# A change to a kernel

A Trainium2 kernel in raw Bass. Each change is traced through the code before it is run; then its result is given, and at the end why.

## The inputs

From the reference program:

~~~python
D_MODEL = 1024
BATCH = 1
SEQ = 256
DEPTH = 2
HEAD_DIM = 64
MIX_WIDTH = 768
MEM_HEADS = 4
MEM_WIDTH = MEM_HEADS * HEAD_DIM
N_MEM = 256
A_Q_HEADS = MIX_WIDTH // HEAD_DIM
A_KV_HEADS = 4
A_GROUP = A_Q_HEADS // A_KV_HEADS
WINDOW = 128
BLOCK = 128
B_HEADS = MIX_WIDTH // (2 * HEAD_DIM)
B_VDIM = 2 * HEAD_DIM
Q_BLOCK = 128
D_FF = 3584
N_EXPERTS = 8
TOP_K = 2
MOE_BLOCK = 128
EPS = 1e-6
NEG_INF = -1e30
N_EVEN = (DEPTH + 1) // 2
N_ODD = DEPTH // 2
A_QW = A_Q_HEADS * HEAD_DIM
A_KVW = A_KV_HEADS * HEAD_DIM
A_IN = A_QW + 2 * A_KVW + MEM_WIDTH
B_IN = 3 * MIX_WIDTH + MEM_WIDTH
OUT_IN = MIX_WIDTH + MEM_WIDTH
kernel_name = 'hybrid_swa_diffattn_memory_moe_encoder'
_drawn_inputs = setup_inputs
def setup_inputs(seed: int = 0) -> dict:
    key = jax.random.key(seed)
    ks = jax.random.split(key, 20)
    f32 = jnp.float32
    def w(k, shape, fan_in):
        return jax.random.normal(k, shape, f32) * fan_in ** -0.5
    x = jax.random.normal(ks[0], (BATCH, SEQ, D_MODEL), f32)
    mem = jax.random.normal(ks[1], (BATCH, N_MEM, D_MODEL), f32)
    norm_g = 1.0 + 0.05 * jax.random.normal(ks[2], (DEPTH, 4, D_MODEL), f32)
    mem_norm_g = 1.0 + 0.05 * jax.random.normal(ks[3], (D_MODEL,), f32)
    w_mem_kv = w(ks[4], (D_MODEL, 2 * MEM_WIDTH), D_MODEL)
    a_w_in = w(ks[5], (N_EVEN, D_MODEL, A_IN), D_MODEL)
    a_sink = 0.5 * jax.random.normal(ks[6], (N_EVEN, A_Q_HEADS), f32)
    a_w_out = w(ks[7], (N_EVEN, OUT_IN, D_MODEL), OUT_IN)
    b_w_in = w(ks[8], (N_ODD, D_MODEL, B_IN), D_MODEL)
    b_lambda = 0.1 * jax.random.normal(ks[9], (N_ODD, 4, HEAD_DIM), f32)
    b_subln_g = 1.0 + 0.05 * jax.random.normal(ks[10], (N_ODD, B_VDIM), f32)
    b_w_out = w(ks[11], (N_ODD, OUT_IN, D_MODEL), OUT_IN)
    ffn_w_gate = w(ks[12], (N_EVEN, D_MODEL, D_FF), D_MODEL)
    ffn_w_up = w(ks[13], (N_EVEN, D_MODEL, D_FF), D_MODEL)
    ffn_w_down = w(ks[14], (N_EVEN, D_FF, D_MODEL), D_FF)
    moe_w_router = w(ks[15], (N_ODD, D_MODEL, N_EXPERTS), D_MODEL)
    moe_w_gate = w(ks[16], (N_ODD, N_EXPERTS, D_MODEL, D_FF), D_MODEL)
    moe_w_up = w(ks[17], (N_ODD, N_EXPERTS, D_MODEL, D_FF), D_MODEL)
    moe_w_down = w(ks[18], (N_ODD, N_EXPERTS, D_FF, D_MODEL), D_FF)
    return {'x': x, 'mem': mem, 'norm_g': norm_g, 'mem_norm_g': mem_norm_g, 'w_mem_kv': w_mem_kv,
            'a_w_in': a_w_in, 'a_sink': a_sink, 'a_w_out': a_w_out,
            'b_w_in': b_w_in, 'b_lambda': b_lambda, 'b_subln_g': b_subln_g, 'b_w_out': b_w_out,
            'ffn_w_gate': ffn_w_gate, 'ffn_w_up': ffn_w_up, 'ffn_w_down': ffn_w_down,
            'moe_w_router': moe_w_router, 'moe_w_gate': moe_w_gate, 'moe_w_up': moe_w_up, 'moe_w_down': moe_w_down}
def setup_inputs(seed=0):
    import zlib
    import numpy as np
    out = dict(_drawn_inputs(seed))
    spreads = {}
    factors = {}
    for name, (base, spread) in spreads.items():
        noise = np.random.default_rng([zlib.crc32(name.encode()), seed]).standard_normal(out[name].shape)
        drawn = base * np.exp(spread * noise) if base else spread * noise
        out[name] = jnp.asarray(drawn.astype(out[name].dtype))
    for name, factor in factors.items():
        out[name] = (out[name] * factor).astype(out[name].dtype)
    return out
~~~

## The kernel

This version passes the check below. Parts that the changes do not touch are left out, as marked.

~~~python
import math
from contextlib import ExitStack
import concourse.bass as bass
from concourse import mybir
F32 = mybir.dt.float32
F32R = mybir.dt.float32r
I32 = mybir.dt.int32
ACT = mybir.ActivationFunctionType
ALU = mybir.AluOpType
AX = mybir.AxisListType.X
P = 128
D = 1024
# ... lines 13 to 22 left out
DFF = 3584
FCH = 512
NCH = DFF // FCH
# ... lines 26 to 28 left out
CAP = P
ROUNDS = T // CAP
# ... lines 31 to 36 left out
FFN_H = 14
B_SLAB = 7 + 3 * NCH
MOE_H = 2 * (B_SLAB + 7)
EARLY_H = MOE_H + RAW_SLOTS
ROUND_H = 6 * NCH * NE
# ... lines 42 to 65 left out
def build_encoder(nc, x, mem, norm_g, mem_norm_g, w_mem_kv, a_w_in, a_sink, a_w_out, b_w_in, b_lambda,
                  b_subln_g, b_w_out, ffn_gate, ffn_up, ffn_down, router, moe_gate, moe_up, moe_down, out):
    ctx = ExitStack()
    with ctx:
        def sb(name, shape, dt=F32):
            return ctx.enter_context(nc.sbuf_tensor(name, shape, dt))
        def sem(name):
            return ctx.enter_context(nc.semaphore(name))
# ... lines 74 to 85 left out
        before = sb("before", [P, P])
# ... lines 87 to 112 left out
                if len(shape) == 2:
                    v = v.rearrange("p (a b) -> p a b", a=shape[0])
                elif len(shape) == 3:
                    v = v.rearrange("p (a b c) -> p a b c", a=shape[0], b=shape[1])
                return v
        carve = Carve()
        qT = carve(6, T)
        kT = carve(6, T)
        vv = carve(TT, MIX)
        qmT = carve(2, T)
        s_buf = carve(2, TT, T)
        p_buf = carve(PR, TT, T)
        pT = carve(2, TT, T)
        o_raw = carve(6, T)
        sub_r = carve(T)[0:B_HEADS, :]
        sq = carve(2, T)
        lam_in = carve(4, HEAD)
        dist_w = carve(TT, T)
        dist = carve(TT, T)
        mkT = carve(2, T)
        mv = carve(TT, MEMW)
        junk = arena[:, 0:TT * D].rearrange("p (t d) -> p t d", t=TT)
        mem_sb = arena[:, 8192:8192 + TT * D].rearrange("p (t d) -> p t d", t=TT)
        carve = Carve()
        hid = carve(TT, FCH)
        sil = carve(TT, FCH)
        y = carve(TT, D)
        pick = hid[:, 1, 0:TT * P].rearrange("p (t c) -> p t c", t=TT)
        ye_hi, ye_lo = act_hi[:, :, P:2 * P], act_lo[:, :, P:2 * P]
        early = carve(EARLY, 4, 512)
        ss = small[:, 0:2]
        ss4 = small[:, 44:48].rearrange("p (a b) -> p a b", a=2)
        ms = small[:, 2:4]
        root = small[:, 4:6]
        rstd = small[:, 6:8]
        mx, neg, den, e_sink, inv, tot, inv_l = (per_group[:, i, :, :] for i in range(7))
        lam_s = small[:, 32:34]
        lam_e = small[:, 34:36]
        neg_lam = small[:, 36:37]
        sub_gs = small[:, 37:38]
        over_f = small[:, 42:43]
        lg = [rt[:, i, :].rearrange("p (t e) -> p t e", t=TT) for i in range(16)]
        (logit, rev, eq1, mask1, logit2, eq2, mask2, gates, chosen, pos, r_tmp, r_tmp2) = lg[:12]
        m1, m2, r1, r2, m_d, m_e, g1, g2 = (rt[:, 12 + i // 4, (i % 4) * 4:(i % 4) * 4 + TT] for i in range(8))
        m_den = rt[:, 14, 0:TT]
        counts = rt[:, 15, 0:NE]
        bank = [ctx.enter_context(nc.psum_tensor(f"bank{i}", [P, 512], F32)) for i in range(8)]
        landed = [sem(f"landed{i}") for i in range(RAW_SLOTS)]
        early_in = [sem(f"early_in{i}") for i in range(EARLY)]
        cut_hi = sem("cut_hi")
        cut_lo = sem("cut_lo")
        w_used = sem("w_used")
        x_in, mem_in, gains_in, consts_in = sem("x_in"), sem("mem_in"), sem("gains_in"), sem("consts_in")
        cell_set = sem("cell_set")
        g_in = [sem("g_in0"), sem("g_in1")]
        pool_step, consts = sem("pool_step"), sem("consts")
        dve_step = sem("dve_step")
        act_step = sem("act_step")
        g_turned = sem("g_turned")
        squares, mean_sq, rooted = sem("squares"), sem("mean_sq"), sem("rooted")
        normed, turned, act_hi_done, act_done = sem("normed"), sem("turned"), sem("act_hi_done"), sem("act_done")
        evac_act, evac_dve = sem("evac_act"), sem("evac_dve")
        res_done = sem("res_done")
        k_swapped = sem("k_swapped")
        scored, neg_max, exped, inverted = sem("scored"), sem("neg_max"), sem("exped"), sem("inverted")
        scaled0, scaled1, combined = sem("scaled0"), sem("scaled1"), sem("combined")
        prob_turned, probT, pv_done = sem("prob_turned"), sem("probT"), sem("pv_done")
        blk_hi, blk_done, sq_summed = sem("blk_hi"), sem("blk_done"), sem("sq_summed")
        sub_ms, sub_root, sub_spread = sem("sub_ms"), sem("sub_root"), sem("sub_spread")
        sub_y, sub_hi, sub_lo = sem("sub_y"), sem("sub_hi"), sem("sub_lo")
        out_sq = sem("out_sq")
        lam_red, lam_exp = sem("lam_red"), sem("lam_exp")
        silu_done, hid_done = sem("silu_done"), sem("hid_done")
        hid_turned, at_hi_done, at_done = sem("hid_turned"), sem("at_hi_done"), sem("at_done")
        last_hi, last_at = sem("last_hi"), sem("last_at")
        down_ps, y_added = sem("down_ps"), sem("y_added")
        logits_sb = sem("logits_sb")
        logits_ps, gap, gap_exp, chosen_done = sem("logits_ps"), sem("gap"), sem("gap_exp"), sem("chosen_done")
        pos_ps, routed = sem("pos_ps"), sem("routed")
        picked, gathered, xe_hi, xe_done = sem("picked"), sem("gathered"), sem("xe_hi"), sem("xe_done")
# ... lines 193 to 199 stand in the diff
        def t_job(c0, dst):
            return ("T", c0, dst)
        def r_jobs(c0, w, dst):
            return [("R", c0, w, t, dst(t)) for t in range(TT)]
        slabs = {}
        slabs[0] = (w_mem_kv, 0, 512, [t_job(i * P, mkT[:, i, :]) for i in range(2)]
                    + r_jobs(256, 256, lambda t: mv[:, t, :]))
        slabs[1] = (a_w_in[0], MIX, 512, [t_job(i * P, kT[:, i, :]) for i in range(2)]
                    + r_jobs(256, 256, lambda t: vv[:, t, 0:256]))
        for s in range(2):
            slabs[2 + s] = (a_w_in[0], 384 * s, 384, [t_job(i * P, qT[:, 3 * s + i, :]) for i in range(3)])
        slabs[4] = (a_w_in[0], MIX + 512, 256, [t_job(i * P, qmT[:, i, :]) for i in range(2)])
        for s in range(2):
            slabs[5 + s] = (a_w_out[0], 512 * s, 512, r_jobs(0, 512, lambda t, s=s: tok[:, t, 512 * s:512 * s + 512]))
            slabs[B_SLAB + 5 + s] = (b_w_out[0], 512 * s, 512,
                                     r_jobs(0, 512, lambda t, s=s: tok[:, t, 512 * s:512 * s + 512]))
        for s in range(3):
            blocks = [4 * s + i for i in range(4)]
            slabs[B_SLAB + s] = (b_w_in[0], 512 * s, 512,
                                 [t_job(i * P, (qT[:, b, :] if b < 6 else kT[:, b - 6, :]))
                                  for i, b in enumerate(blocks)])
        slabs[B_SLAB + 3] = (b_w_in[0], 2 * MIX, 512, r_jobs(0, 512, lambda t: vv[:, t, 0:512]))
        slabs[B_SLAB + 4] = (b_w_in[0], 2 * MIX + 512, 512, r_jobs(0, 256, lambda t: vv[:, t, 512:768])
                             + [t_job(256 + i * P, qmT[:, i, :]) for i in range(2)])
        TURNS = {s: n for n, s in enumerate(sorted(slabs))}
        A_PROJ, A_OUT = [1, 2, 3, 4], [5, 6]
        def first_bank(s):
            return 4 * ((TURNS[s] + (s in A_OUT)) % 2)
        B_PROJ, B_OUT = list(range(B_SLAB, B_SLAB + 5)), [B_SLAB + 5, B_SLAB + 6]
        def raw_at(c, turns=0):
            if isinstance(turns, int) and EARLY_H <= c + 6 * turns < EARLY_H + EARLY:
                i = c + 6 * turns - EARLY_H
                return early[:, i, :, :], early_in[i], 16
            if (c + 6 * turns >= EARLY_H + EARLY) if isinstance(turns, int) else (c >= MOE_H - 2):
                c -= EARLY
            slot = c % RAW_SLOTS
            return raw[:, slot, :, :], landed[slot], 16 * (c // RAW_SLOTS + 1) + 16 * turns
        def spread_bank(i):
            return (bank[7], score_bank(len(GROUPS) - 3), score_bank(len(GROUPS) - 2))[i]
        LAST_BANKS = [(1, 3), (0, 2)]
        def turn_bank(k, c):
            return bank[(0 if k == B_N else 4) + c // 2]
        def score_bank(g):
            return bank[(2, 3, 6)[(g - PHASES[g >= PHASES[1][0]][0]) % 3]]
        block = ctx.enter_context(nc.Block())
        @block.sync
        def _(sp):
            def load(h, c, src, view=None, moe=False):
                if moe and isinstance(h, int) and EARLY_H <= h < EARLY_H + EARLY:
                    i = h - EARLY_H
                    sp.wait_ge(sub_lo, B_HEADS // 2)
                    dst, here = early[:, i, :, :], early_in[i]
                else:
                    behind = moe and not (isinstance(h, int) and h < EARLY_H)
                    slot = (c - (EARLY if behind else 0)) % RAW_SLOTS
                    if not isinstance(h, int) or h >= RAW_SLOTS:
                        first = behind and isinstance(h, int) and h < EARLY_H + EARLY + RAW_SLOTS
                        sp.wait_ge(cut_lo, h - (RAW_SLOTS - 1) - (EARLY if first else 0))
                    dst, here = raw[:, slot, :, :], landed[slot]
                if view is None:
                    dst = dst.rearrange("p a n -> p (a n)").rearrange("p (q n) -> p q n", q=2)
                else:
                    dst = dst[:, :, 0:view]
                sp.dma_start(dst, src).then_inc(here, 16)
            def load_cols(h, c, w, c0, width):
                v = w.rearrange("(k p) f -> p k f", p=P)
                for i in range(2):
                    load(h + i, c + i, v[:, 4 * i:4 * i + 4, c0:c0 + width], width)
            def load_chunk(h, c, w, j, moe=False, halves=range(2)):
                v = w.rearrange("(k p) (j f) -> j p k f", p=P, f=FCH)[j]
                for i in halves:
                    load(h + i, c + i, v[:, 4 * i:4 * i + 4, :], FCH, moe)
            def load_down(h, c, w, j, moe=False):
                v = w.rearrange("(j q p) n -> j p q n", q=FT, p=P)[j]
                for i in range(2):
                    load(h + i, c + i, v[:, 2 * i:2 * i + 2, :], None, moe)
            def load_slab(s):
                w, c0, width, _ = slabs[s]
                load_cols(2 * s, 2 * s, w, c0, width)
            sp.dma_start(g_rows[0:8, :], mem_norm_g.rearrange("(c p) -> c p", p=P)).then_inc(gains_in, 16)
# ... lines 280 to 287 left out
            load_chunk(FFN_H, FFN_H, ffn_gate[0], 0)
            load_chunk(FFN_H + 2, FFN_H + 2, ffn_up[0], 0)
            with sp.Fori(1, NCH) as j:
                c = FFN_H - 2
# ... lines 292 to 294 left out
            load_down(FFN_H + 40, FFN_H + 40, ffn_down[0], NCH - 1)
            for s in B_PROJ + B_OUT:
                load_slab(s)
            def load_experts(base):
# ... lines 299 to 319 left out
                with sp.Fori(4, NCH) as j:
                    chunk(c + 6 * j, 0, j, 0, j - 1)
                with sp.Fori(1, NE) as e:
                    chunk(c + 42 * e, e, 0, e - 1, NCH - 1)
                    with sp.Fori(1, NCH) as j:
                        chunk(c + 42 * e + 6 * j, e, j, e, j - 1)
                load_down(c + ROUND_H, c + ROUND_H, moe_down[0, NE - 1], NCH - 1, True)
# ... lines 327 to 329 left out
            with sp.If(over > CAP):
# ... lines 331 to 336 left out
        def _(pool):
# ... lines 338 to 386 left out
            for t in range(TT):
                nc.gpsimd.tensor_tensor(tok[:, t, :], tok[:, t, :], g_row[:, 1, :], ALU.mult).then_inc(rows_done, 1)
        @block.scalar
        def _(act):
            def cut(h, width=512):
                src, here, n = raw_at(h)
                ring = h % CUT_SLOTS
                act.wait_ge(here, n)
                if h >= CUT_SLOTS:
                    act.wait_ge(w_used, h - (CUT_SLOTS - 1))
                nc.scalar.activation(w_hi[:, ring, :, 0:width], src[:, :, 0:width],
                                     ACT.Copy).then_inc(cut_hi, 1)
# ... lines 399 to 409 left out
            def cut_next(s):
                for h in (2 * s + 2, 2 * s + 3):
                    cut(h, width_of(h))
# ... lines 413 to 506 left out
            def first_chunk(c, n, tiles):
                cut(c + 3)
                silu(n, tiles, c)
                cut(c + 4)
                cut(c + 5)
# ... lines 512 to 542 left out
            cut(0, width_of(0))
            act.wait_ge(g_turned, 2)
            turn_rows(0, MEM_N)
            cut(1, width_of(1))
# ... lines 547 to 571 left out
            cut(FFN_H + 2)
            first_chunk(FFN_H, 0, TT)
            with act.Fori(1, NCH - 1) as j:
                chunk(FFN_H - 2, j, j, TT)
            chunk(FFN_H - 2, NCH - 1, NCH - 1, TT, last_cut=False)
            act.wait_ge(hid_turned, NCH)
            act.wait_ge(down_ps, 3 * (NCH - 2) + 2)
            hi_of_hidden(0, 0).then_inc(last_hi, 1)
            cut(FFN_H + 41)
            act.wait_ge(w_used, FFN_H + 40)
            hi_of_hidden(1, 1).then_inc(at_hi_done, 1)
            load_table(ACT.Sqrt)
            cut(FFN_H + 42)
            act.wait_ge(y_added, 4 * NCH - 1)
            squares_of(y, 0)
            cut(FFN_H + 43)
            root_of(0, 1)
            act.wait_ge(y_added, 4 * NCH + 1)
# ... lines 590 to 613 left out
            cut(MOE_H + 2)
# ... lines 615 to 633 left out
            def experts(r):
                c = MOE_H + r * ROUND_H
                n0 = NCH + r * NCH * NE
# ... lines 637 to 640 left out
                def rest(e):
                    chunk(c + 6, 7 * e, n0 + 7 * e + 1, 1)
                    with act.Fori(2, NCH - 1) as j:
# ... lines 644 to 656 left out
                hidden_hi(n0 + NE * NCH - 1, 1, 1)
                cut(c + ROUND_H + 1)
# ... lines 659 to 662 left out
            with act.If(over > CAP):
                for h in range(3):
                    cut(MOE_H + ROUND_H + h)
                experts(1)
            load_table(ACT.Sqrt)
            act.wait_ge(y_final, 1)
            norm(y)
        @block.vector
        def _(dve):
            steps = [0]
            squares_seen = [0]
            def chained(ins):
                steps[0] += 1
                ins.then_inc(dve_step, 1)
                dve.wait_ge(dve_step, steps[0])
            def cut(c, turns=0, width=512):
                ring = c % CUT_SLOTS
                dve.wait_ge(cut_hi, c + 1 + 6 * turns)
                nc.vector.tensor_tensor(w_lo[:, ring, :, 0:width], raw_at(c, turns)[0][:, :, 0:width],
                                        w_hi[:, ring, :, 0:width].bitcast(F32), ALU.subtract).then_inc(cut_lo, 1)
            def width_of(h):
                return slabs[h // 2][2] if h // 2 in slabs else 512
            def cut_next(s):
                for h in (2 * s + 2, 2 * s + 3):
                    cut(h, 0, width_of(h))
# ... lines 688 to 695 left out
            def mean_of(t0, t1):
                nc.vector.tensor_scalar(ms[:, t0:t1], ss[:, t0:t1], 1.0 / D, EPS,
                                        ALU.mult, ALU.add).then_inc(mean_sq, 1)
# ... lines 699 to 702 left out
            def inverse_of(t0, t1):
                roots_seen[0] += 1
                dve.wait_ge(rooted, roots_seen[0])
                chained(nc.vector.reciprocal(rstd[:, t0:t1], root[:, t0:t1]))
# ... lines 707 to 721 left out
            def out_gains(s, i, r):
# ... lines 723 to 729 left out
                chained(nc.vector.tensor_tensor(tok[:, 0, cols], bank[b][:, :], g_row[:, r % 2, cols], ALU.mult))
            def y_gains(r, t):
                dve.wait_ge(g_in[r % 2], 16 * (r // 2 + 1))
                chained(nc.vector.tensor_tensor(tok[:, t, :], y[:, t, :], g_row[:, r % 2, :], ALU.mult))
            def residual(t):
                nc.vector.scalar_tensor_tensor(out=x_sb[:, t, :], in0=tok[:, t, :], scalar=rstd[:, t:t + 1],
                                               in1=x_sb[:, t, :], op0=ALU.mult,
                                               op1=ALU.add).then_inc(res_done, 1)
            def add_out():
                chained(nc.vector.tensor_tensor(ss, ss4[:, 0, :], ss4[:, 1, :], ALU.add))
# ... lines 740 to 751 left out
            def max_of(g):
# ... lines 753 to 756 left out
                if kind != "M":
                    slope = slopes(A_HEADS if kind == "A" else B_HEADS)[h]
                    d = dist_w if kind == "A" else dist
                    chained(nc.vector.scalar_tensor_tensor(
                        out=s_buf[:, g % 2, :, :], in0=d[:, :, :], scalar=-slope / SCALE, in1=src,
                        op0=ALU.mult, op1=ALU.add))
                    src = s_buf[:, g % 2, :, :]
                chained(nc.vector.reduce_max(mx[:, b, :], src, AX))
# ... lines 765 to 770 left out
            def normalise(g):
# ... lines 772 to 775 left out
                if kind == "A":
                    chained(nc.vector.tensor_tensor(tot[:, b, :], d, e_sink[:, b, :], ALU.add))
# ... lines 778 to 784 left out
                chained(nc.vector.reciprocal(inv[:, b, :], d))
                chained(nc.vector.tensor_scalar(inv_l[:, b, :], inv[:, b, :], neg_lam, None, ALU.mult))
                dve.wait_ge(scaled0, scaled_upto(g))
                dve.wait_ge(scaled1, scaled_upto(g))
                for t in range(TT):
                    last = nc.vector.scalar_tensor_tensor(
                        out=p_buf[:, b, t, :], in0=p_buf[:, b, t, :], scalar=inv_l[:, b, t:t + 1],
                        in1=p_buf[:, (g - 1) % PR, t, :], op0=ALU.mult, op1=ALU.add)
# ... lines 793 to 803 left out
            def second_cut(s):
                cut(2 * s + 3, 0, width_of(2 * s + 3))
            def attention(phase):
                last_slab = (A_PROJ, B_PROJ)[phase][-1]
                g0, g1 = PHASES[phase]
                for g in range(g0, g1):
# ... lines 810 to 812 left out
                    if phase == 1 and g == g1 - 3:
                        dve.wait_ge(sq_summed, B_HEADS)
                        nc.vector.tensor_scalar(sub_r[:, :], bank[7][0:B_HEADS, 0:T], 1.0 / P, EPS,
                                                ALU.mult, ALU.add).then_inc(sub_ms, 1)
# ... lines 817 to 853 left out
            def add_down(m, h, after={}):
                for i in range(4):
                    t, f = i // 2, i % 2
                    if i < 3:
                        dve.wait_ge(down_ps, 3 * m + i + 1)
                    else:
                        dve.wait_ge(w_used, h + 1)
                    dst = y[:, t, 512 * f:512 * f + 512]
                    dve.wait_ge(y_added, 4 * m + i + 1)
                    nc.vector.tensor_tensor(dst, bank[4 + f][:, :], dst, ALU.add).then_inc(y_added, 1)
                    if i in after:
                        after[i]()
            def chunk(c, turns, n, tiles, after_turn=None, after_hidden=None, down=None, last_cut=True):
                cut(c + 2, turns)
                cut(c + 3, turns)
                hidden_lo(n - 1, tiles)
                if after_turn:
                    after_turn()
                cut(c + 4, turns)
                cut(c + 5, turns)
                hidden(n, tiles, c + 6 * turns)
                if after_hidden:
                    after_hidden()
                cut(c + 6, turns)
                if down is not None:
                    add_down(down, c + 5 + 6 * turns)
                if last_cut:
                    cut(c + 7, turns)
            def first_chunk(c, n, tiles):
                for i in range(3, 6):
                    cut(c + i)
                hidden(n, tiles, c)
            nc.vector.memset(cell[:, 0:1], 1.0).then_inc(cell_set, 1)
            chained(nc.vector.memset(one_col[:, :], 0.0))
            nc.vector.memset(one_col[:, B_HEADS:B_HEADS + 1], 1.0)
            dve.wait_ge(g_turned, 1)
            nc.vector.tensor_copy(g_col[:, :], bank[0][:, 0:40]).then_inc(g_turned, 1)
            norm_rows(mem_sb)
            cut(0)
            turn_rows(0, MEM_N)
            cut(1)
            dve.wait_ge(turned, 4)
            norm_rows(x_sb)
            cut_next(0)
            turn_rows(1, A_N, range(KC // 2))
            evacuate(0)
            turn_rows(1, A_N, range(KC // 2, KC))
            dve.wait_ge(consts_in, 16 * 4)
            nc.vector.tensor_scalar(sink8[:, :], sink[:, :], 1.0 / SCALE, None, ALU.mult)
            nc.vector.tensor_scalar(sub_gs, sub_g[:, :], 1.0 - LAMBDA_INIT, None, ALU.mult)
            dve.wait_ge(act_step, 1)
            nc.vector.tensor_tensor(router2[:, :, NE:2 * NE], router_sb[:, :, :],
                                    router2[:, :, 0:NE].bitcast(F32), ALU.subtract).then_inc(act_step, 1)
            dve.wait_ge(consts, 6)
            chained(nc.vector.scalar_tensor_tensor(out=dist[:, :, :], in0=dist_w[:, :, :], scalar=-1.0,
                                                   in1=dist_w[:, :, :], op0=ALU.mult, op1=ALU.max))
            chained(nc.vector.tensor_scalar(dist_w[:, :, :], dist[:, :, :], float(WINDOW), FAR, ALU.is_gt, ALU.mult))
            chained(nc.vector.tensor_tensor(dist_w[:, :, :], dist_w[:, :, :], dist[:, :, :], ALU.add))
            lam4 = lam_in[:, :, :].rearrange("p (a b) d -> p a b d", b=2)
            chained(nc.vector.tensor_tensor(lam4[:, :, 0, :], lam4[:, :, 0, :], lam4[:, :, 1, :], ALU.mult))
            nc.vector.reduce_sum(lam_s, lam4[:, :, 0, :], AX).then_inc(lam_red, 1)
            for s in A_PROJ[:-1]:
                cut_next(s)
                evacuate(s)
            dve.wait_ge(lam_exp, 1)
            chained(nc.vector.tensor_tensor(neg_lam, lam_e[:, 1:2], lam_e[:, 0:1], ALU.subtract))
            chained(nc.vector.tensor_scalar(neg_lam, neg_lam, -LAMBDA_INIT, None, ALU.add))
            def last_projection(s, g0):
                cut(2 * s + 2, 0, width_of(2 * s + 2))
                max_of(g0)
                max_of(g0 + 1)
                evacuate(s)
            last_projection(A_PROJ[-1], PHASES[0][0])
            attention(0)
            for i, s in enumerate(A_OUT):
                cut_next(s)
                out_gains(s, i, 0)
            dve.wait_ge(out_sq, 2)
            add_out()
            norm_rows(x_sb)
            turn_rows(2, FFN_N)
            cut(FFN_H + 2)
            first_chunk(FFN_H, 0, TT)
            with dve.Fori(1, NCH - 1) as j:
                chunk(FFN_H - 2, j, j, TT, down=j - 1)
            chunk(FFN_H - 2, NCH - 1, NCH - 1, TT, last_cut=False)
# ... lines 940 to 946 stand in the diff
            add_down(NCH - 1, FFN_H + 41, {1: lambda: (dve.wait_ge(y_added, 4 * NCH - 1), y_gains(1, 0))})
            dve.wait_ge(y_added, 4 * NCH + 1)
            add_y(1)
            norm_rows(x_sb)
            cut(FFN_H + 43)
            turn_rows(3, B_N)
            for s in B_PROJ[:-1]:
                cut_next(s)
                evacuate(s)
            last_projection(B_PROJ[-1], PHASES[1][0])
            attention(1)
            sub_rows(0)
            sub_rows(1)
            sub_los(0)
            sub_los(1)
            sub_rows(2)
            finish_block(len(GROUP_OF) - 1)
            sub_los(2)
            for i, s in enumerate(B_OUT):
                cut_next(s)
                out_gains(s, i, 2)
            dve.wait_ge(out_sq, 4)
            add_out()
            norm_rows(x_sb)
            turn_rows(4, MOE_N)
            def per_expert(v):
                return v.unsqueeze(2).broadcast_to([P, TT, NE])
            dve.wait_ge(logits_ps, 1)
            nc.vector.tensor_copy(logitT[:, :], bank[2][0:2 * NE, 0:T]).then_inc(logits_sb, 1)
            dve.wait_ge(logits_ps, 2)
            logit_parts = bank[0][:, 0:TT * 2 * NE].rearrange("p (t x e) -> p x t e", t=TT, x=2)
            chained(nc.vector.tensor_copy(r_tmp, logit_parts[:, 0]))
            chained(nc.vector.tensor_tensor(logit, logit_parts[:, 1], r_tmp, ALU.add))
            def top(src, best, eq, first, mask):
                chained(nc.vector.reduce_max(best, src, AX))
                chained(nc.vector.tensor_tensor(eq, src, per_expert(best), ALU.is_equal))
                chained(nc.vector.tensor_tensor(eq, eq, rev, ALU.mult))
                chained(nc.vector.reduce_max(first, eq, AX))
                chained(nc.vector.tensor_tensor(mask, eq, per_expert(first), ALU.is_equal))
            top(logit, m1, eq1, r1, mask1)
            chained(nc.vector.scalar_tensor_tensor(out=logit2, in0=mask1, scalar=-3e38, in1=logit,
                                                   op0=ALU.mult, op1=ALU.add))
            top(logit2, m2, eq2, r2, mask2)
            nc.vector.tensor_tensor(m_d, m2, m1, ALU.subtract).then_inc(gap, 1)
            nc.vector.tensor_tensor(chosen, mask1, mask2, ALU.add).then_inc(chosen_done, 1)
            dve.wait_ge(gap_exp, 1)
            chained(nc.vector.tensor_scalar(m_den, m_e, 1.0, None, ALU.add))
            chained(nc.vector.reciprocal(g1, m_den))
            chained(nc.vector.tensor_tensor(g2, m_e, g1, ALU.mult))
            chained(nc.vector.tensor_tensor(r_tmp, mask1, per_expert(g1), ALU.mult))
            chained(nc.vector.tensor_tensor(r_tmp2, mask2, per_expert(g2), ALU.mult))
            chained(nc.vector.tensor_tensor(gates, r_tmp, r_tmp2, ALU.add))
            dve.wait_ge(pos_ps, 1)
            chained(nc.vector.tensor_copy(pos, bank[1][:, 0:TT * NE].rearrange("p (t e) -> p t e", t=TT)))
            def pick_rows(dst, e, done):
                for t in range(TT):
                    col = NE * t
                    last = nc.vector.tensor_scalar(dst[:, t, :], slot_no[:, :],
                                                   rt[:, 9, :][:, bass.ds(e + col, 1)],
                                                   rt[:, 8, :][:, bass.ds(e + col, 1)], ALU.is_equal, ALU.mult)
                last.then_inc(done, 1)
            def gathered_lo(q):
                for i in range(2):
                    dve.wait_ge(xe_hi, 2 * q + i + 1)
                    nc.vector.tensor_tensor(act_lo[:, 4 * i:4 * i + 4, 0:P],
                                            bank[1 + 2 * i][:, :].rearrange("p (c t) -> p c t", c=4),
                                            act_hi[:, 4 * i:4 * i + 4, 0:P].bitcast(F32),
                                            ALU.subtract).then_inc(xe_done, 1)
            def expert_out(q):
                for f in range(2):
                    dve.wait_ge(ye_hi_done, 2 * q + f + 1)
                    nc.vector.tensor_tensor(ye_lo[:, 4 * f:4 * f + 4, :],
                                            bank[4 + f][:, :].rearrange("p (c t) -> p c t", c=4),
                                            ye_hi[:, 4 * f:4 * f + 4, :].bitcast(F32),
                                            ALU.subtract).then_inc(ye_done, 1)
            def add_scattered(q, e, t, banks=(1, 3)):
                dve.wait_ge(scattered, 2 * q + t + 1)
                dve.wait_ge(y_acc, 2 * q + t + 1)
                for f in range(2):
                    dst = y[:, t, 512 * f:512 * f + 512]
                    last = nc.vector.scalar_tensor_tensor(
                        out=dst, in0=bank[banks[f]][:, :], scalar=rt[:, 7, :][:, bass.ds(e + NE * t, 1)], in1=dst,
                        op0=ALU.mult, op1=ALU.add)
                last.then_inc(y_acc, 1)
            def experts(r):
                c = MOE_H + r * ROUND_H
                n0 = NCH + r * NCH * NE
                q0 = r * NE
                gathered_lo(q0)
                first_chunk(c, n0, 1)
                c -= 2
                def rest(e):
                    prev = not isinstance(e, int) or e >= 1
                    q = q0 + e - 1
                    chunk(c + 6, 7 * e, n0 + 7 * e + 1, 1,
                          (lambda: add_scattered(q, e - 1, 0)) if prev else None,
                          (lambda: add_scattered(q, e - 1, 1)) if prev else None)
                    with dve.Fori(2, NCH - 1) as j:
                        chunk(c, 7 * e + j, n0 + 7 * e + j, 1)
                    last = isinstance(e, int) and e == NE - 1
                    def next_pick(e):
                        dve.wait_ge(pick_ps, q0 + e)
                        pick_rows(pick, e, picked)
                    chunk(c + 36, 7 * e, n0 + 7 * e + 6, 1,
                          None if last else (lambda: next_pick(e + 1)),
                          None if last else (lambda: gathered_lo(q0 + e + 1)), last_cut=not last)
                rest(0)
                with dve.Fori(1, NE - 1) as e:
                    chunk(c, 7 * e, n0 + 7 * e, 1)
                    expert_out(q0 + e - 1)
                    rest(e)
                chunk(c, 7 * (NE - 1), n0 + 7 * (NE - 1), 1)
                expert_out(q0 + NE - 2)
                rest(NE - 1)
                hidden_lo(n0 + NE * NCH - 1, 1, 1)
                cut(c + ROUND_H + 1)
                expert_out(q0 + NE - 1)
                for t in range(TT):
                    add_scattered(q0 + NE - 1, NE - 1, t, LAST_BANKS[t])
                dve.wait_ge(y_acc, 2 * NE * (r + 1) + 1)
            pick_rows(pick, 0, picked)
            dve.wait_ge(pos_ps, 2)
            chained(nc.vector.tensor_copy(counts, bank[5][:, 0:NE]))
            chained(nc.vector.reduce_max(over_f, counts, AX))
            nc.vector.tensor_copy(over_i[:, :], over_f).then_inc(routed, 1)
            dve.wait_ge(routed, 1)
            cut(MOE_H + 2)
# ... lines 1074 to 1081 stand in the diff
                experts(1)
            nc.vector.memset(over_f, 0.0).then_inc(y_final, 1)
            y_gains(4, 0)
            add_y(4)
        @block.tensor
        def _(pe):
            def three(o, l_hi, l_lo, r_hi, r_lo, start, stop):
                nc.tensor.matmul(o, l_hi, r_hi, start=start, stop=False)
                nc.tensor.matmul(o, l_hi, r_lo, start=False, stop=False)
                return nc.tensor.matmul(o, l_lo, r_hi, start=False, stop=stop)
            def project(s, k_ready=None, between=None):
                n = TURNS[s]
                if n >= 2:
                    pe.wait_ge(evac_act, n - 1)
                    pe.wait_ge(evac_dve, n - 1)
                jobs = slabs[s][3]
                for i in range(2):
                    h = 2 * s + i
                    ring = h % CUT_SLOTS
                    if k_ready is not None:
                        pe.wait_ge(act_done, 4 * k_ready + 2 * i + 2)
                    pe.wait_ge(cut_lo, h + 1)
                    for b, job in enumerate(jobs):
                        for a in range(4):
                            k = 4 * i + a
                            o = bank[first_bank(s) + b]
                            if job[0] == "T":
                                c0 = job[1]
                                lh, ll = (m[:, ring, a, c0:c0 + P] for m in (w_hi, w_lo))
                                last = three(o[:, 0:T], lh, ll, act_hi[:, k, :], act_lo[:, k, :], k == 0, k == KC - 1)
                            else:
                                _, c0, w, t, _ = job
                                last = three(o[:, 0:w], act_hi[:, k, t * P:(t + 1) * P], act_lo[:, k, t * P:(t + 1) * P],
                                             w_hi[:, ring, a, c0:c0 + w], w_lo[:, ring, a, c0:c0 + w],
                                             k == 0, k == KC - 1)
                    last.then_inc(w_used, 1)
                    if between and i == 0:
                        between()
            def turn_rows(k):
                for t in range(TT):
                    pe.wait_ge(normed, TT * k + t + 1)
                    for c in range(KC):
                        last = nc.tensor.transpose(
                            turn_bank(k, c)[:, (c % 2) * T + t * P:(c % 2) * T + (t + 1) * P],
                            tok[:, t, c * P:(c + 1) * P], ident[:, :])
                        if t == TT - 1 and c % 2 == 1:
                            last.then_inc(turned, 1)
            def scores(g):
                kind, h, c = GROUPS[g]
                if g >= 3:
                    pe.wait_ge(*((exped, g - 2) if GROUPS[g - 3][0] == "M" else (neg_max, g - 2)))
                if kind == "A":
                    kv = h // 3
                    half, q = h % 2, qT[:, h // 2, :]
                    k = kT[:, kv // 2 if kv % 2 == half else 2 + kv // 2, :]
                elif kind == "B":
                    half, q, k = c, qT[:, h, :], kT[:, h, :]
                else:
                    half, q, k = h % 2, qmT[:, h // 2, :], mkT[:, h // 2, :]
                rows = slice(half * HEAD, half * HEAD + HEAD)
                for t in range(TT):
                    last = nc.tensor.matmul(score_bank(g)[:, t * T:(t + 1) * T], q[rows, t * P:(t + 1) * P], k[rows, :],
                                            start=True, stop=True)
                last.then_inc(scored, 1)
            def turn_probs(v):
                g = GROUP_OF[v]
                if combines(g):
                    pe.wait_ge(combined, combined_upto(g))
                else:
                    pe.wait_ge(scaled0, scaled_upto(g))
                    pe.wait_ge(scaled1, scaled_upto(g))
                if v >= 2:
                    pe.wait_ge(probT, v - 1)
                for kt in range(TT):
                    for t in range(TT):
                        last = nc.tensor.transpose(bank[v % 2][:, kt * T + t * P:kt * T + (t + 1) * P],
                                                   p_buf[:, g % PR, t, kt * P:(kt + 1) * P], ident[:, :])
                last.then_inc(prob_turned, 1)
            def values(v):
                g = GROUP_OF[v]
# ... lines 1162 to 1301 left out
            gate_or_up(FFN_H, FFN_H, 0, TT, 2)
            gate_or_up(FFN_H + 2, FFN_H + 2, 2, TT)
            def dense_chunk(j, between=None):
                c = FFN_H - 2
# ... lines 1306 to 1310 left out
            with pe.Fori(1, NCH - 1) as j:
                dense_chunk(j)
            dense_chunk(NCH - 1, lambda: turn_hidden(NCH - 1, TT))
            dense_down(FFN_H + 40, FFN_H + 40, NCH - 1, last=True)
# ... lines 1315 to 1345 left out
            pe.wait_ge(rows_done, 2)
# ... lines 1347 to 1371 left out
            def experts(r):
                c = MOE_H + r * ROUND_H
                n0 = NCH + r * NCH * NE
# ... lines 1375 to 1392 left out
                def rest(e):
# ... lines 1394 to 1398 left out
                    with pe.Fori(2, NCH - 1) as j:
# ... lines 1400 to 1417 left out
                expert_down(c + ROUND_H, c + ROUND_H, n0 + NE * NCH - 1, False, True, place=1)
# ... lines 1419 to 1423 left out
            with pe.If(over > CAP):
# ... lines 1425 to 1446 left out
~~~

## The check

Each version is built for the chip and then run in the instruction-level simulator with its race detector on. The run must end, and the outputs must be finite and agree with the reference within bounds. A version can fail by a data race, a semaphore race, a deadlock, NaN or inf, wrong values, a read of memory that it has not written, or a refusal by the build. The simulator fills memory that was never written with NaN and refuses most reads of bytes that still belong to an earlier tile.

## Change 1, to the kernel above

~~~diff
--- before.py
+++ after.py
@@ -193,7 +193,7 @@
         ye_hi_done, ye_done = sem("ye_hi_done"), sem("ye_done")
         pick_ps, pick_T = sem("pick_ps"), sem("pick_T")
         scattered, y_acc = sem("scattered"), sem("y_acc")
-        rows_done, moved, y_final = sem("rows_done"), sem("moved"), sem("y_final")
+        rows_done, y_final = sem("rows_done"), sem("y_final")
         stored = sem("stored")
         MEM_N, A_N, FFN_N, B_N, MOE_N = range(5)
         row_gains = [norm_g[0, 1], norm_g[0, 3], norm_g[1, 1], norm_g[1, 2], norm_g[1, 3]]
@@ -940,7 +940,8 @@
             def last_tile0():
                 dve.wait_ge(last_hi, 1)
                 lo_of_hidden(0, 0).then_inc(last_at, 1)
-            add_down(NCH - 2, FFN_H + 39, {1: last_tile0, 2: lambda: cut(FFN_H + 41)})
+            add_down(NCH - 2, FFN_H + 39, {1: last_tile0})
+            cut(FFN_H + 41)
             dve.wait_ge(at_hi_done, NCH)
             lo_of_hidden(1, 1).then_inc(at_done, 1)
             cut(FFN_H + 42)
@@ -1074,8 +1075,7 @@
             over = dve.value_load(over_i[0:1, 0:1], min_val=0, max_val=T)
             experts(0)
             with dve.If(over > CAP):
-                nc.vector.tensor_scalar(pos, pos, -float(CAP), None, ALU.add).then_inc(moved, 1)
-                dve.wait_ge(moved, 1)
+                chained(nc.vector.tensor_scalar(pos, pos, -float(CAP), None, ALU.add))
                 for h in range(3):
                     cut(MOE_H + ROUND_H + h)
                 pick_rows(pick, 0, picked)
~~~

### Trace

1. The diff, hunk by hunk.
   - Hunk 1 drops the semaphore `moved`; `rows_done` and `y_final` remain.
   - Hunk 2 takes `cut(FFN_H + 41)` out of the callbacks of `add_down(NCH - 2, FFN_H + 39, ...)` and puts it after the call. It touches the `w_lo` ring, `cut_hi`, `cut_lo`, `w_used`, `down_ps`, `y_added` and banks 4 and 5.
   - Hunk 3, inside `with dve.If(over > CAP):`, replaces an increment of and wait on `moved` by `chained(...)` on `pos`, so it touches `dve_step` and the Python counter `steps[0]`.

2. Hunk 1: is `moved` used elsewhere? In the printed lines only the vector engine's branch named it, and both uses go. The other engines' branch bodies are partly left out and are not guessed at.

3. Hunk 2, half numbers. With c = FFN_H-2 = 12 and turns 6, `chunk(..., last_cut=False)` cuts c+2+36 to c+6+36, that is FFN_H+36 to FFN_H+40, or 50 to 54. Half 55 (FFN_H+41) is the one that moved. Halves 52 and 53 hold the down weights of chunk 5; 54 and 55 those of chunk 6.

4. Can the later cut close a cycle? `add_down` at i = 3 waits `w_used >= h + 1` = 54, meaning halves 0 to 53 are used. The tensor engine needs `cut_lo` up to 54 for that, and those cuts precede. Half 55 is first needed in `dense_down(FFN_H + 40, ...)`, which follows `dense_chunk(NCH - 1, ...)`. The body of `dense_down` is left out.

5. ScalarE side: after `last_hi` it runs its own `cut(FFN_H + 41)`, then `act.wait_ge(w_used, FFN_H + 40)`, again 54. None of these waits on the vector cut of 55. The SP load of 55 waits for a `cut_lo` of at most 55-(RAW_SLOTS-1), which older cuts supply. In the loop chunks the order is already `add_down` then `cut(c + 7)`.

6. Data order for the moved cut: it waits `cut_hi >= 56`, and ScalarE reached that only after `w_used` freed the ring slot. `cut_lo` still rises in half order, since no other cut lies between. The moved cut keeps its waits.

7. Hunk 3, operands: `pos` is a view of `rt` in SBUF, read and written in place with two immediates, as before. The next reader is `pick_rows`, which takes `rt[:, 9, :]`, the row of `pos`, as a scalar operand. The Trainium skill's Vector page warns that such a scalar can be read stale without a semaphore between; `chained` does wait on completion, so within the taken branch the read is ordered.

8. Hunk 3, the count. `chained` does `steps[0] += 1`, `ins.then_inc(dve_step, 1)`, `dve.wait_ge(dve_step, steps[0])`. The Python increment happens once while the kernel is traced; the semaphore increment happens only if the branch runs. Call the count before the branch N. Inside, the wait is for N+1.

9. What follows the branch? `nc.vector.memset(over_f, 0.0).then_inc(y_final, 1)`, then `y_gains(4, 0)`, whose multiply is `chained`: it adds one and waits for N+2.
   - Taken: N+1 inside, N+2 after; the wait is met.
   - Not taken: `dve_step` stands at N and becomes N+1 with the multiply, while the wait asks N+2. No later instruction on this queue can run to supply the missing one, and `dve_step` is incremented only by `chained`.
   
   The removed `moved` lay outside this counter, so skipping the branch left the count true.

10. Which way does the branch go? `over` is the largest of the eight `counts`, against CAP = 128. There are 256 tokens with two experts each, 512 choices, mean 64 per expert. Router weights are independent normals with scale `fan_in ** -0.5`, and `factors` is empty, so no expert is favoured by design. Attention averaging gives tokens some shared component, which tilts the loads, but distance slopes keep many heads local; a largest load near 90 to 100 is plausible. More than half of all tokens choosing one expert is unlikely, though not excluded by the code.

11. Other `chained` calls under control flow: in the printed text of `experts`, `chunk`, `add_scattered` and `pick_rows` none appears, so the skew is exactly one. `first_chunk` calls `hidden`, whose body is left out.

12. Weighing: hunks 1 and 2 close. Hunk 3 ties a trace-time count to a run-time branch. With the expected routing the branch is skipped, the vector engine should stop at the wait in `y_gains(4, 0)`, and the final rows would never be finished. The forecast is a hang; a pass would need an expert with more than 128 tokens.

Verdict before the run: it deadlocks (chance of passing: 8 in 100).

### Result

The version deadlocked.

~~~text
DeadlockException: Deadlock detected!
simulate(): machine quiescent with 9 timeline(s) still parked — deadlock:
  Core 0: DVE waits for an instruction of its own.
  The program has branches, so an instruction said to be still to come may never run.
  Core 0: DVE is stuck at I-4093 (EventSemaphore, just before kernel.py:697): dve_step (Sem123) is 132 and must be >= 133. DVE I-4096 (TensorTensor, kernel.py:733) would add 1, but comes 2 instructions after this wait, on the same engine; 2 more instructions would add to it.
  Core 0: PE is stuck at I-8771 (EventSemaphore, just after kernel.py:1369): barrier_Pool_Activation_PE_DVE_SP_release (Sem97) is 0 and must be >= 1. PL I-8778 (EventSemaphore) would add 4, but comes 1 instruction after I-8777, where PL is stuck.
  Core 0: PL is stuck at I-8777 (EventSemaphore, just after kernel.py:388): barrier_Pool_Activation_PE_DVE_SP_gather (Sem96) is 1 and must be >= 4. SP I-8774 (Drain, just after kernel.py:334) would add 1, but comes 3 instructions after I-599, where SP is stuck; 2 more instructions would add to it.
  Core 0: ACT is stuck at I-2271 (Activation, kernel.py:428): mean_sq (Sem127) is 14 and must be >= 15. DVE I-4094 (TensorScalarPtr, kernel.py:697) would add 1, but comes 1 instruction after I-4093, where DVE is stuck; 1 more instruction would add to it.
  Core 0: SP is stuck at I-599 (DMACopy, kernel.py:334): res_done (Sem135) is 6 and must be >= 7. DVE I-4101 (Tensor
~~~

## Trying a fix

Steps 8 and 9 found it: DVE waits with `dve_step` at 132 for 133, after the multiply of `y_gains(4, 0)`; the skipped `chained` on `pos` owes the missing one. A repair must make that increment unconditional; hoisting it before `dve.If` still drops `moved`.

~~~diff
--- before.py
+++ after.py
@@ -1075,6 +1075,6 @@
             over = dve.value_load(over_i[0:1, 0:1], min_val=0, max_val=T)
             experts(0)
+            chained(nc.vector.tensor_scalar(pos, pos, -float(CAP), None, ALU.add))
             with dve.If(over > CAP):
-                chained(nc.vector.tensor_scalar(pos, pos, -float(CAP), None, ALU.add))
                 for h in range(3):
                     cut(MOE_H + ROUND_H + h)
~~~

The increment and its wait now run on both paths, so the trace-time count matches `dve_step` again. On the skipped path `pos` is shifted although no printed line reads it afterwards; on the taken path `pick_rows` still follows the wait. The new write comes after the earlier `pick_rows` reads on the same engine. A left-out reader of that row of `rt`, or a race in the final rows that the hang hid, is the remaining small risk. Chance of passing: 94 in 100.

The patched version passed the check.

The run confirms that the hang is gone on the skipped path; the taken branch stayed unexercised, and the patched version was not run on a chip. The patch cures the fault. It gives up confining the update of `pos` to the branch: one instruction and its wait now run always. "must make that increment unconditional" is too strong: an increment and wait on a semaphore outside the counter could have stayed inside the branch.

## Why change 1 failed

The rule comes from the code: `steps[0] += 1` happens when the kernel is traced, `ins.then_inc(dve_step, 1)` only when the instruction runs, so a skipped `chained` call leaves every later `chained` wait one short, unless something else makes up the increment. Before the change `moved` protected these lines: its increment and wait were skipped or run together. A chip would stop too whenever the branch is skipped (not run): the Trainium skill's page on debugging hangs lists an unsatisfiable semaphore wait as a cause.

The trace in hindsight. The forecast was right. Steps 8 and 9 decided it. One detail is false: step 7 speaks of two immediates, but the `tensor_scalar` on `pos` takes one, `-float(CAP)`, and `None`; its conclusion about ordering does not rest on that.

Step 10 was a guess about routing; the result settles it for this run, since a taken branch would have met the wait. Steps 9 and 11 rested partly on left-out lines, such as the bodies of `hidden` and `hidden_lo`, for the skew being exactly one; the printed shortfall is one. Steps 3 to 6 on the moved `cut(FFN_H + 41)` are supported: the patched version leaves it in place and passed.

To carry over. When an instruction inside a run-time branch increments a semaphore whose expected value is a Python counter, follow the skipped path and compare the counter with the increments that actually run before the next wait after the branch.
